# A change to a kernel

A Trainium2 kernel in raw Bass. Each change is traced through the code before it is run; then its result is given, and at the end why.

## The inputs

From the reference program:

~~~python
D_MODEL = 2048
BATCH = 1
SEQ = 256
DEPTH = 1
PLE_DIM = 256
A_HEADS = 16
A_KV_GROUPS = 4
A_REP = A_HEADS // A_KV_GROUPS
HEAD_DIM = 64
A_WIDTH = A_HEADS * HEAD_DIM
A_KV_WIDTH = A_KV_GROUPS * HEAD_DIM
CMP_LEN = 32
CMP_STRIDE = 16
CMP_RATIO = CMP_LEN // CMP_STRIDE
SEL_BLOCK = 64
SEL_TOP_N = 16
WINDOW = 512
Q_BLOCK = 128
FORCE_BONUS = 1000.0
B_WIDTH = D_MODEL // 2
B_GROUPS = 8
B_GROUP_DIM = B_WIDTH // B_GROUPS
B_CHUNK = 128
N_BRANCHES = 2
NEG = -1e30
EPS = 1e-6
IN_SPLITS = [A_WIDTH,
             6 * A_KV_WIDTH,
             3 * A_HEADS,
             A_WIDTH,
             2 * B_WIDTH,
             B_WIDTH,
             N_BRANCHES * D_MODEL]
IN_WIDTH = int(sum(IN_SPLITS))
SPLIT_IDX = [int(c) for c in np.cumsum(IN_SPLITS)[:-1]]
DEPTH_2 = 2
N_META = 16
GRID_W = 64
EPS_2 = 1e-5
N_EVEN = (DEPTH_2 + 1) // 2
N_ODD = DEPTH_2 // 2
SSD_HEAD_DIM = 64
SSD_WIDTH = D_MODEL
SSD_HEADS = SSD_WIDTH // SSD_HEAD_DIM
SSD_GROUPS = 8
SSD_STATE = 128
def setup_inputs(seed=0):
    out = dict(first_inputs(seed))
    for name, value in second_inputs(seed + 1).items():
        if name != "x":
            out[name + "_2"] = value
    return out
def setup_inputs(seed=0):
    import zlib
    import numpy as np
    out = dict(_drawn_inputs(seed))
    spreads = {}
    factors = {'cmp_pe_k': 8.0,
     'cmp_w1_k': 3.673,
     'cmp_w2_k': 3.627,
     'cmp_pe_v': 5.703,
     'ln_v_g': 7.526,
     'ln_v_b': 8.0,
     'sgu_b': 4.974,
     'e_norm_g_2': 3.155,
     'e_conv_b_2': 3.18,
     'e_ssd_norm_g_2': 4.87,
     'e_dw_b_2': 7.323,
     'e_ln_g_2': 8.0,
     'e_ln_b_2': 8.0,
     'o_norm_g_2': 8.0,
     'o_rpb_2': 8.0,
     'final_norm_g_2': 22.166,
     'e_D_2': 37.911}
    for name, (base, spread) in spreads.items():
        noise = np.random.default_rng([zlib.crc32(name.encode()), seed]).standard_normal(out[name].shape)
        drawn = base * np.exp(spread * noise) if base else spread * noise
        out[name] = __import__('jax').numpy.asarray(drawn.astype(out[name].dtype))
    for name, factor in factors.items():
        out[name] = (out[name] * factor).astype(out[name].dtype)
    return out
~~~

## The kernel

This version passes the check below. Parts that the changes do not touch are left out, as marked.

~~~python
from contextlib import ExitStack
import concourse.bass as bass
from concourse import mybir
F = mybir.dt.float32
R = mybir.dt.float32r
ALU = mybir.AluOpType
ACT = mybir.ActivationFunctionType
AX = mybir.AxisListType
ds = bass.ds
P = 128
D = 2048
DT = D // P
S1 = 256
META = 16
T2 = S1 + META
HD = 64
NEG = -1e30
UNITS = 32
HEADS, GROUPS = 16, 4
CMP_LEN, CMP_STRIDE = 32, 16
# ... lines 21 to 23 left out
BW = 1024
BG = 8
EPS1 = 1e-6
SH, SG, SN = 32, 8, 128
K5, K31 = 5, 31
EPS2 = 1e-5
GRID = 64
KH, KWIN = 4, 16
C_GATE = AW + 6 * GROUPS * HD
C_ZA = C_GATE + 3 * HEADS
C_UV = C_ZA + AW
C_ZB = C_UV + 2 * BW
C_MERGE = C_ZB + BW
E_Z, E_XS, E_BC, E_DT = 0, D, 2 * D, 3 * D
# ... lines 38 to 45 stand in the diff
NROW = R_META + META
CH = 2048
RING = 4
SEED = 3
_STREAMS = [("kvc", 1, 4, 2), ("qa", 1, 4, 2), ("qb", 1, 4, 2), ("kvs", 1, 4, 2), ("gate", 0, 1, 1), ("kvw", 1, 4, 2), ("zuz", 8, 32, 16),
# ... lines 51 to 57 left out
        self.name, self.its, self.chunks, self.pairs, self.c0, self.p0 = name, its, chunks, pairs, c0, p0
        self.end = c0 + chunks
        self.ppi = pairs // its if its else pairs
ST = {}
_c = _p = 0
for _n, _i, _k, _q in _STREAMS:
    ST[_n] = Stream(_n, _i, _k, _q, _c, _p)
# ... lines 65 to 70 left out
_SPLITS = [("h1", 4), ("p", 1), ("oa1", 4), ("ob1", 4), ("merged", 4), ("x1", 4), ("h2", 4), ("ya", 4),
           ("yb", 4), ("h3", 4), ("o3", 4)]
SPL = {}
_g = 0
# ... lines 75 to 81 stand in the diff
    for _h in range(2):
        _who = LO_ENGINE.get(_n, "dve")
# ... lines 84 to 87 left out
TMPC = {"gg": 0, "z2": 8}
# ... lines 89 to 91 left out
    def do(self, ins):
        ins.then_inc(self.sem, 1)
        self.n += 1
    def sync(self, back=0):
        self.eng.wait_ge(self.sem, self.n - back)
def build(nc, A, out):
    with ExitStack() as ctx:
# ... lines 99 to 101 left out
        def S(name):
            if name not in sems:
                sems[name] = ctx.enter_context(nc.semaphore(name))
            return sems[name]
# ... lines 106 to 108 left out
        MH = sb("op_hi", [P, DT, T2], R)
        ML = sb("op_lo", [P, DT, T2], R)
        RES = sb("residual", [P, DT, T2])
        PC = sb("param_cols", [P, DT, NROW])
        ident = sb("ident", [P, P])
# ... lines 114 to 116 left out
        rstd = sb("rstd", [P, T2])
        ms = sb("ms", [P, T2])
        slopes = sb("slopes", [P, HEADS])
        nslopes = sb("nslopes", [P, HEADS])
        gates = sb("gates", [P, 2, 3 * HEADS])
        small = sb("small", [P, 64])
        Dcol = sb("d_cols", [P, DT])
        AN = 20352
        arena = sb("arena", [P, AN])
        ps = ctx.enter_context(nc.psum_tensor("ps", [P, 8, 512], F))
        def ar(off, *dims):
            n = 1
            for d in dims:
                n *= d
            assert off + n <= AN, (off, dims)
            v = arena[:, off:off + n]
            if len(dims) == 1:
                return v
            names = "abcd"[:len(dims)]
# ... lines 136 to 142 stand in the diff
        KX = ar(6144, 4, S1)
        SOb = ar(9856, 2, 2, S1)
# ... lines 145 to 147 left out
        W1 = [ar(6144, CMP_LEN, P), ar(10240, CMP_LEN, P)]
        W2 = [ar(5120, P), ar(5248, P)]
        peT = ar(5376, 2, CMP_LEN)
# ... lines 151 to 175 left out
        GA = ar(2048, 16, S1)
# ... lines 177 to 183 left out
        XBC = ar(4352, 32, T2)
# ... lines 185 to 210 left out
        YRS = ar(19444, T2)
# ... lines 212 to 226 left out
        bias_dram = nc.dram_tensor("bias_by_column", [SH, GRID, 7, GRID], F, kind="Internal").ap()
        cum_dram = nc.dram_tensor("cum_rows", [2 * SH, T2], F, kind="Internal").ap()
# ... lines 229 to 251 left out
        acc_free = S("acc_free")
        src_ready, mh_ready, ml_ready = S("src_ready"), S("mh_ready"), S("ml_ready")
# ... lines 254 to 300 left out
        def halves(eng, kind, c):
            for n in range(2):
                if kind == "act":
                    split_hi(eng, c, n)
                else:
                    split_lo(eng, kind, c, n)
# ... lines 307 to 321 left out
        def multiply(pe, s, i, n, NT, off=0, tile0=0, need=None):
# ... lines 323 to 344 left out
        def stream_pe(pe, name, NT=S1, off=0, tile0=0, need=None, lo=0, hi=None):
            s = ST[name]
            for i in range(lo, s.chunks if hi is None else hi):
                for n in range(2):
                    multiply(pe, s, i, n, NT, off, tile0, need)
# ... lines 350 to 367 left out
        def split_op_act(act, name, src, hi, per, free_at=0, only=None):
            g0, n = SPL[name]
            if free_at:
                act.wait_ge(half_done, 2 * free_at)
            for g in range(n) if only is None else [only]:
                act.wait_ge(src_ready, g0 + g + 1)
                nc.scalar.activation(hi(g), src(g), ACT.Copy).then_inc(mh_ready, 1)
        def split_op_dve(dve, name, src, hi, lo, g):
# ... lines 376 to 386 stand in the diff
                if by_group is not None:
                    act.wait_ge(by_group, g + 1)
                if e or g >= 2:
                    act.wait_ge(norm_sqfree, 4 * e + g - 1)
                nc.scalar.activation(SQX[:, g % 2, :, 0:NT], src(g), ACT.Square).then_inc(norm_sq, 1)
            act.wait_ge(norm_ms, e + 1)
            nc.scalar.activation(rstd[:, 0:NT], ms[:, 0:NT], ACT.Sqrt).then_inc(norm_rt, 1)
        def norm_pe(pe, name, NT, bank=4):
            e = NORM[name]
            for g in range(4):
                pe.wait_ge(norm_half, 4 * e + g + 1)
                for t in range(2):
                    mm = nc.tensor.matmul(ps[:, bank, 0:NT], ones[:, :], SQX[:, g % 2, t, 0:NT],
                                          start=(g == 0 and t == 0), stop=(g == 3 and t == 1))
                mm.then_inc(norm_sqfree, 1)
        def norm_dve(dve, v, name, NT, eps, bank=4, width=D):
            e = NORM[name]
            for g in range(4):
                dve.wait_ge(norm_sq, 4 * e + g + 1)
                nc.vector.tensor_tensor(SQX[:, g % 2, 0:2, 0:NT], SQX[:, g % 2, 0:2, 0:NT], SQX[:, g % 2, 2:4, 0:NT],
                                        ALU.add).then_inc(norm_half, 1)
            dve.wait_ge(norm_sqfree, 4 * e + 4)
            nc.vector.tensor_scalar(ms[:, 0:NT], ps[:, bank, 0:NT], 1.0 / width, eps, ALU.mult,
                                    ALU.add).then_inc(norm_ms, 1)
            dve.wait_ge(norm_rt, e + 1)
            v.do(nc.vector.reciprocal(rstd[:, 0:NT], rstd[:, 0:NT]))
            v.sync()
        def apply_dve(dve, v, name, src, row, NT, off=0, dst=None):
            g0, _ = SPL[name]
            at = (lambda g: SQX[:, g % 2, :, 0:NT]) if dst is None else dst
            for g in range(5):
                if g < 4:
                    if g >= 2 and dst is None:
                        dve.wait_ge(ml_ready, g0 + g - 1)
                    for t in range(4):
                        ins = nc.vector.scalar_tensor_tensor(
                            out=at(g)[:, t, :], in0=src(g)[:, t, :], scalar=PC[:, 4 * g + t, row:row + 1],
                            in1=rstd[:, 0:NT], op0=ALU.mult, op1=ALU.mult)
                    ins.then_inc(src_ready, 1)
                if g >= 1:
                    split_op_dve(dve, name, at, op(MH, NT), op(ML, NT), g - 1)
        sq_done, sq_used, sq_total = S("sq_done"), S("sq_used"), S("sq_total")
        def hi_scaled(act, name, src, row, g, free_at):
# ... lines 430 to 435 left out
            ins.then_inc(mh_ready, 1)
        def lo_scaled(dve, name, src, row, g):
            g0, _ = SPL[name]
            dve.wait_ge(mh_ready, g0 + g + 1)
            for t in range(4 * g, 4 * g + 4):
                x = src(t)
                NT = x.shape[-1]
                ins = nc.vector.scalar_tensor_tensor(out=ML[:, t, 0:NT], in0=x, scalar=PC[:, t, row:row + 1],
                                                     in1=MH[:, t, 0:NT].bitcast(F), op0=ALU.mult, op1=ALU.subtract)
            ins.then_inc(ml_ready, 1)
        def square_pair(act, e, j, src):
            if j >= 3:
                act.wait_ge(sq_used, 7 * e + j - 2)
            nc.scalar.activation(SQZ[:, 0 if j == 0 else 1 + j % 2, :, 0:src.shape[-1]], src, ACT.Square).then_inc(sq_done, 1)
        def sum_pair(dve, e, j, NT):
# ... lines 451 to 453 left out
            nc.vector.tensor_tensor(SQZ[:, 0, :, 0:NT], SQZ[:, 0, :, 0:NT], SQZ[:, 1 + j % 2, :, 0:NT], ALU.add).then_inc(sq_used, 1)
# ... lines 455 to 457 left out
                mm = nc.tensor.matmul(ps[:, bank, 0:NT], ones[:, :], SQZ[:, 0, k, 0:NT], start=(k == 0), stop=(k == 1))
            mm.then_inc(sq_total, 1)
# ... lines 460 to 479 stand in the diff
            load_chunk(sp_eng, s, 0, raw[s.c0 % RING][:, 0:DT * 48].rearrange("p (t n) -> p t n", t=DT),
                       W_in[:, :, C_GATE:C_ZA])
# ... lines 482 to 499 left out
            def load_rows(G):
                for hp in range(2):
                    sp_eng.wait_ge(S("rows_used"), G * 4 + (2 * hp - 2 + SEED))
                    src = bass.AP(cum_dram.tensor, G * (4 * T2) + hp * 2 * T2,
# ... lines 504 to 508 left out
            def load_bias(H):
                e = H % 6
                sp_eng.wait_ge(S("bias_used"), max(0, 2 * (H // 2) - 4) + SEED)
                for r in range(2):
                    row = KH - 1 - r
                    src = bass.AP(bias_dram.tensor, H * (GRID * 7 * GRID) + row * GRID,
# ... lines 515 to 535 left out
        def _(pool):
            g = Steps(pool, S("pool_step"))
            def side(name):
                stream_side(pool, "pool", name)
            def one(name, chunks=1):
                for i in range(chunks):
                    halves(pool, "pool", ST[name].c0 + i + 2)
            def diag(t, cmp, step):
                nc.gpsimd.affine_select(out=t[:, :], in_=ones[:, :], compare_op=cmp, fill=0.0, base=0,
                                        pattern=[[step, P]], channel_multiplier=-step).then_inc(S("consts_ready"), 1)
            g.do(nc.gpsimd.memset(ones[:, :], 1.0))
            g.sync()
# ... lines 548 to 571 stand in the diff
            g.do(nc.gpsimd.iota(dmi[:, 0:P], pattern=[[-1, P]], base=0, channel_multiplier=1))
            g.do(nc.gpsimd.iota(dmi[:, P:384], pattern=[[-1, S1]], base=P, channel_multiplier=1))
# ... lines 574 to 592 left out
            pool.sem_inc(S("masks_ready"), 1)
            pool.wait_ge(S("hid_summed"), 2)
            for half in range(2):
                ins = nc.gpsimd.memset(VCB[half], 0.0)
            ins.then_inc(S("vcb_zeroed"), 1)
            side("qb")
# ... lines 599 to 604 stand in the diff
            for n in ("upa", "upb", "out1", "pgate", "gv"):
                side(n)
            one("dt")
            for n in ("gg", "xs", "bc", "zb2", "z2", "oa", "ob", "v"):
                side(n)
            pool.wait_ge(S("bias_stored"), 7 * 16)
            pool.wait_ge(ml_ready, sum(SPL["h3"]))
# ... lines 612 to 623 left out
            pool.sem_inc(S("bias_used"), SEED)
# ... lines 625 to 633 left out
        def _(act):
            a = Steps(act, S("act_step"))
            def side(name, evac=None, **kw):
                stream_side(act, "act", name, evac, **kw)
# ... lines 638 to 647 left out
            def via_tmp(fn, name, NT):
                def evac(j, par):
                    if TMPC[name] + j >= 2:
# ... lines 651 to 682 stand in the diff
            side("qb", copy_to(qkvT[:, 4:8], ACT.Copy, S1, scale=HD ** -0.5))
            silu_hidden(1)
            side("kvs", copy_to(qkvT[:, 12:16], ACT.Copy, S1))
# ... lines 686 to 691 left out
            for h in range(HEADS):
                r = NC * (h % 8)
                nc.scalar.dma_start(VCB[h // 8][r:r + NC, (h % 8) * HD:(h % 8 + 1) * HD],
                                    VCN[0:NC, (h // 4) * HD:(h // 4 + 1) * HD]).then_inc(S("vcb_landed"), 16)
            act.wait_ge(S("cmp_shifted"), 1)
            nc.scalar.activation(Pc, Pc, ACT.Exp).then_inc(S("cmp_exp"), 1)
            def kvw_extra(i):
                if i == 2:
                    act.wait_ge(S("pct_psum"), 1)
                    nc.scalar.activation(PcT[0:120], ps[0:120, 6, :].rearrange("p (a b n) -> p a b n", a=2, b=2),
                                         ACT.Copy).then_inc(S("pct_ready"), 1)
# ... lines 703 to 709 left out
            def attn_exp(U):
                b, n = U % 2, P * (U % 4 // 2 + 1)
                act.wait_ge(S("a_negmax"), U + 1)
                for h in range(2):
                    ins = nc.scalar.activation(SOb[:, b, h, 0:n], SOb[:, b, h, 0:n], ACT.Exp, bias=small[:, 2 * b + h:2 * b + h + 1],
                                               accum_out=small[:, 8 + 2 * b + h:9 + 2 * b + h])
# ... lines 716 to 731 left out
            nc.scalar.dma_start(WS, A["sgu_w"][0].rearrange("g t s -> t g s")).then_inc(S("ws_landed"), 16)
# ... lines 733 to 736 left out
            for m in range(mg.chunks):
# ... lines 738 to 741 left out
                if m % 2 == 1:
# ... lines 743 to 745 left out
                    nc.scalar.activation(dst, ps[:, pairof((mg.p0 + j) % 2), 0:S1],
                                         ACT.Copy if j < 8 else ACT.Sigmoid).then_inc(acc_free, 1)
# ... lines 748 to 753 left out
                if m == 3:
                    nc.scalar.activation(ZB, ZB, ACT.Silu).then_inc(S("zb_silu"), 1)
# ... lines 756 to 763 stand in the diff
                if m == 9:
                    for i in range(4):
                        act.wait_ge(S("vn_psum"), i + 1)
                        nc.scalar.activation(VN[:, i // 2, 4 * (i % 2):4 * (i % 2) + 4, :],
                                             ps[:, 4 + i, :].rearrange("p (a n) -> p a n", a=4), ACT.Copy).then_inc(S("vn_ready"), 1)
# ... lines 769 to 773 left out
            for i in range(2):
                for j in range(4 * i, 4 * i + 4):
                    act.wait_ge(S("ple_psum"), j + 1)
                    nc.scalar.activation(PLEb[:, 2 * j:2 * j + 2, :], ps[:, pairof((s.p0 + j) % 2), 0:S1], ACT.Copy).then_inc(acc_free, 1)
# ... lines 778 to 823 left out
            for half in range(2):
                bc = XBC[:, 16 + 8 * half:24 + 8 * half, :]
# ... lines 826 to 857 left out
            nc.scalar.dma_start(TAB[0:SH, :, 48:48 + 31], A["o_rpb_2"][0][:, KH:KH + 7, :]).then_inc(S("tab_landed"), 16)
            def ya_square(j):
                act.wait_ge(S("tmp_used"), TMPC["z2"] + j + 1)
# ... lines 861 to 873 left out
            ya_hi(3, ST["z2"].end)
# ... lines 875 to 877 left out
            for row in range(7):
                nc.scalar.dma_start(bias_dram[:, :, row, :], bass.AP(tab_dram.tensor, row * P + GRID - 1,
                                                                     [[7 * P, SH], [-1, GRID], [1, GRID]])).then_inc(S("bias_stored"), 16)
# ... lines 881 to 888 stand in the diff
                        act.wait_ge(norm_sqfree, 4 * cf + g - 1)
                        nc.scalar.activation(SQX[:, g % 2, :, :], op(GU, T2)(g), ACT.Square).then_inc(norm_sq, 1)
                if i == 5:
                    act.wait_ge(norm_ms, cf + 1)
                    nc.scalar.activation(rstd[:, :], ms[:, :], ACT.Sqrt).then_inc(norm_rt, 1)
# ... lines 894 to 921 left out
            def vo_copies(tq):
                for kt in range(3):
                    i = 3 * tq + kt
                    act.wait_ge(S("vo_psum"), i + 1)
                    n = P if kt < 2 else META
                    nc.scalar.activation(VO[0:n, kt, 512 * tq:512 * tq + 512], ps[0:n, 4 + i % 4, :],
# ... lines 928 to 935 stand in the diff
            kq, z3 = ST["kq"], ST["z3"]
            def soft_exp(U):
                b = U % 2
                act.wait_ge(S("n_negmax"), U + 1)
                for e in range(2):
                    ins = nc.scalar.activation(SO[:, b, e, :], SO[:, b, e, :], ACT.Exp, bias=small[:, 16 + 2 * b + e:17 + 2 * b + e],
                                               accum_out=small[:, 20 + 2 * b + e:21 + 2 * b + e])
                ins.then_inc(S("n_exp"), 1)
            def pt_copies(U):
# ... lines 945 to 947 left out
                nc.scalar.activation(PT2[0:META], ps[0:META, 7, 0:S1].rearrange("p (e n) -> p e n", e=2), ACT.Copy).then_inc(S("n_pt"), 1)
# ... lines 949 to 978 left out
        def _(dve):
            v = Steps(dve, S("dve_step"))
            V = nc.vector
            def side(name, evac=None, **kw):
                stream_side(dve, "dve", name, evac, **kw)
            def one(name, chunks=1):
                for i in range(chunks):
                    halves(dve, "dve", ST[name].c0 + i + 2)
            def tl(j, base=0):
                return slice(base + 2 * j, base + 2 * j + 2)
            v.do(V.memset(small[:, :], 0.0))
# ... lines 990 to 1009 stand in the diff
                    dve.wait_ge(S("hid_summed"), 1)
                for half in range(2):
                    src = qkvT[:, 8 + 2 * j + half, :]
# ... lines 1013 to 1024 stand in the diff
                for half in range(2):
                    ins = V.tensor_scalar(KCD[HD * half:HD * (half + 1), gg, :],
                                          ps[o:o + HD, 5, NC * (gg // 2):NC * (gg // 2 + 1)], 1.0, None, ALU.mult)
# ... lines 1028 to 1043 left out
            V.tensor_tensor(Pc3, Pc3, cmx.unsqueeze(2).to_broadcast([P, 32, NC]), ALU.subtract).then_inc(S("cmp_shifted"), 1)
            def swap_halves(br, t):
                src = qkvT[:, 12 + 4 * br + t, :]
                V.tensor_copy(KX[0:HD, 2 * br + t, :], src[HD:P])
                V.tensor_copy(KX[HD:P, 2 * br + t, :], src[0:HD]).then_inc(S("kx_ready"), 1)
# ... lines 1049 to 1072 left out
            def attn_soft(U):
# ... lines 1074 to 1077 left out
                for h in range(2):
                    H = 2 * (U // 4) + h
# ... lines 1080 to 1084 left out
            def attn_norm(U):
                b, qb, branch = U % 2, U % 4 // 2, U % 2
# ... lines 1087 to 1095 left out
            def attn_take(U):
                i, qb = U // 4, U % 4 // 2
                dve.wait_ge(S("a_pv"), U + 1)
                at = P * (U % 4 // 2)
                V.tensor_copy(OA[:, i, P * qb:P * qb + P], ps[:, 7, at:at + P]).then_inc(S("a_acc"), 1)
# ... lines 1101 to 1111 left out
            for m in range(mg.chunks):
# ... lines 1113 to 1118 left out
                if m == 2:
                    dve.wait_ge(S("v_sum"), 1)
                    v.do(V.tensor_scalar(ms[:, 0:S1], ps[:, 4, 0:S1], 1.0 / BW, None, ALU.mult))
                    v.sync()
# ... lines 1123 to 1131 stand in the diff
                    for t in range(8):
                        v.do(V.scalar_tensor_tensor(out=Vv[:, t, :], in0=Vv[:, t, :], scalar=PC[:, t, R_LNV:R_LNV + 1],
                                                    in1=rstd[:, 0:S1], op0=ALU.mult, op1=ALU.mult))
# ... lines 1135 to 1138 left out
                if m == 8:
                    v.sync()
                    for t in range(8):
                        V.tensor_scalar(Vv[:, t, :], Vv[:, t, :], PC[:, 8 + t, R_LNV:R_LNV + 1], None, ALU.add).then_inc(S("v_normed"), 1)
# ... lines 1143 to 1169 left out
            def up_a(j, par):
                g_ = GA[:, tl(j), :]
# ... lines 1172 to 1282 left out
            def conv31(tile, part):
# ... lines 1284 to 1296 left out
                for n in range(cuts[part], cuts[part + 1]):
                    d = taps[n] - mid
                    lo, hi = max(0, -d), T2 - max(0, d)
# ... lines 1300 to 1322 left out
            def conv5(name, half):
                def evac(j, par):
# ... lines 1325 to 1330 left out
                    for tap in (0, 1, 3, 4):
                        d = tap - 2
                        lo, hi = max(0, -d), T2 - max(0, d)
# ... lines 1334 to 1343 left out
            side("xs", conv5("xs", 0), extra=conv_tile(4))
# ... lines 1345 to 1349 left out
            side("bc", conv5("bc", 1), extra=conv_tile(8))
# ... lines 1351 to 1383 left out
            for it in range(SG // 2):
                for gg in range(2):
# ... lines 1386 to 1388 left out
                    def masked_cb(cols):
                        for d, st, lo, hi, at in cols:
                            n = P if st < 2 else META
                            dlo, dn = P * st, n
                            src = ps[0:n, (6, 7, 5)[st], :]
# ... lines 1394 to 1418 left out
            def z2_times(j, par):
                times(XS, "z2", T2)(j, par)
                if j % 2 == 1:
                    dve.wait_ge(S("tmp_used"), TMPC["z2"] + j + 1)
                    dve.sem_inc(src_ready, 1)
# ... lines 1424 to 1429 left out
            side("z2", z2_times, extra=conv_tile(12), pre=z2_pre)
# ... lines 1431 to 1433 left out
            ya_lo(3)
            v.sync()
# ... lines 1436 to 1443 stand in the diff
                V.tensor_tensor(YT, ps[:, pairof(par), 0:T2], YRS.unsqueeze(1).to_broadcast([P, 2, T2]), ALU.mult).then_inc(acc_free, 1)
                dve.wait_ge(acc_free, ST["oa"].p0 + j + 1)
                r = RES[:, tl(j), 0:T2]
                v.do(V.tensor_tensor(r, r, YT, ALU.add))
                v.sync()
            cf = NORM["cf"]
            def cf_half(g):
                dve.wait_ge(norm_sq, 4 * cf + g + 1)
                V.tensor_tensor(SQX[:, g % 2, 0:2, :], SQX[:, g % 2, 0:2, :], SQX[:, g % 2, 2:4, :],
                                ALU.add).then_inc(norm_half, 1)
            def cf_steps(i):
# ... lines 1455 to 1460 left out
                if i in (1, 2):
                    for gq in (2 * i - 2, 2 * i - 1):
                        gu = op(GU, T2)(gq)
                        V.tensor_tensor(gu, gu, ms[:, :].unsqueeze(1).to_broadcast([P, 4, T2]), ALU.subtract).then_inc(S("cf_centred"), 1)
# ... lines 1465 to 1498 left out
            def ob_add(j, par):
                add_res(T2)(j, par)
                if j % 2 == 1:
                    dve.wait_ge(acc_free, ST["ob"].p0 + j + 1)
                    dve.sem_inc(src_ready, 1)
# ... lines 1504 to 1512 left out
            h3_lo(2)
            h3_lo(3)
# ... lines 1515 to 1522 stand in the diff
                V.scalar_tensor_tensor(out=dst[:, tl(j), 0:NT], in0=ps[:, pairof(p % 2), 0:NT], scalar=by,
                                       in1=rstd[:, off:off + NT].unsqueeze(1).to_broadcast([P, 2, NT]),
# ... lines 1525 to 1527 left out
            side("v", v_evac, extra=odd_scale)
# ... lines 1529 to 1539 left out
            def soft(U):
# ... lines 1541 to 1545 left out
                V.tensor_tensor(SO[:, b], BIAS[:, p:p + 2, qt, :], ps[:, 4:6, 0:T2], ALU.add).then_inc(S("bias_used"), 1)
# ... lines 1547 to 1574 left out
            def gate_o(i):
# ... lines 1576 to 1578 left out
                if i % 2 == 1:
                    dve.wait_ge(S("o_gated"), i + 1)
                    dve.sem_inc(src_ready, 1)
# ... lines 1582 to 1596 left out
            dve.sem_inc(S("odd_done"), 8)
            norm_dve(dve, v, "fin2", S1, EPS2)
            for t in range(DT):
                V.scalar_tensor_tensor(out=XF[:, t, :], in0=RES[:, t, META:T2], scalar=PC[:, t, R_FNORM:R_FNORM + 1],
                                       in1=rstd[:, 0:S1], op0=ALU.mult, op1=ALU.mult).then_inc(S("xf_ready"), 1)
            for i in range(8):
                dve.wait_ge(S("out_psum"), i + 1)
                V.tensor_copy(onat[:, i % 2, 512 * (i // 2):512 * (i // 2) + 512], ps[:, 4 + i % 4, :]).then_inc(S("out_ready"), 1)
        @block.tensor
# ... lines 1606 to 1637 stand in the diff
            T.matmul(ps[:, 5, 0:2 * NC], W2[0], hid.rearrange("p a n -> p (a n)"), start=True, stop=True).then_inc(S("kc_psum"), 1)
            hidden(1)
            stream_pe(pe, "kvs")
            pe.wait_ge(S("hid_ready"), 2)
            pe.wait_ge(S("kcd_ready"), 1)
            for a_ in range(2):
# ... lines 1644 to 1677 left out
            def a_scores(U):
                i, qb, branch = U // 4, U % 4 // 2, U % 2
# ... lines 1680 to 1690 left out
            def a_sums(U):
                i, qb, branch = U // 4, U % 4 // 2, U % 2
# ... lines 1693 to 1709 left out
            for U in range(UNITS):
                b, blocks = U % 2, U % 4 // 2 + 1
# ... lines 1712 to 1845 left out
            cf = NORM["cf"]
# ... lines 1847 to 1952 left out
~~~

## The check

Each version is built for the chip and then run in the instruction-level simulator with its race detector on. The run must end, and the outputs must be finite and agree with the reference within bounds. A version can fail by a data race, a semaphore race, a deadlock, NaN or inf, wrong values, a read of memory that it has not written, or a refusal by the build. The simulator fills memory that was never written with NaN and refuses most reads of bytes that still belong to an earlier tile.

## Change 1, to the kernel above

~~~diff
--- before.py
+++ after.py
@@ -38,8 +38,8 @@
 E_ZB = E_DT + 2 * SH
 E_GV = E_ZB + D
 E_GG = E_GV + D
-(R_NORM, R_FINAL, R_ENORM, R_SSD, R_ONORM, R_FNORM, R_LNG, R_LNB, R_DWB, R_LNV) = range(10)
-R_DW = 10
+(R_FINAL, R_ENORM, R_SSD, R_ONORM, R_FNORM, R_LNG, R_LNB, R_DWB, R_LNV) = range(9)
+R_DW = 9
 R_CW = R_DW + K31
 R_CB = R_CW + 2 * K5
 R_META = R_CB + 2
@@ -75,7 +75,7 @@
 for _n, _k in _SPLITS:
     SPL[_n] = (_g, _k)
     _g += _k
-LO_ENGINE = {"gg": "pool", "xs": "pool", "bc": "pool", "z2": "pool"}
+LO_ENGINE = {"kvc": "pool", "gg": "pool", "xs": "pool", "bc": "pool", "z2": "pool"}
 LO = []
 _done = {"dve": 0, "pool": 0}
 for _n in STREAM_OF:
@@ -136,7 +136,9 @@
             kw = {names[i]: dims[i] for i in range(len(dims))}
             return v.rearrange(f"p ({' '.join(names)}) -> p {' '.join(names)}", **kw)
         SQX = ar(16724, 2, 4, T2)
-        xnat = ar(0, 2, D)
+        xnat = ar(14336, 2, D)
+        hnat = ar(0, 2, D)
+        NGB = RES[:, 0:8, 0:S1]
         PR = ar(11392, D)
         qkvT = ar(0, 20, S1)
         Vn = ar(5120, 2, 2, S1)
@@ -376,11 +378,14 @@
             g0, n = SPL[name]
             dve.wait_ge(mh_ready, g0 + g + 1)
             nc.vector.tensor_tensor(lo(g), src(g), hi(g).bitcast(F), ALU.subtract).then_inc(ml_ready, 1)
+        def h1_psum(g):
+            b = 4 + 2 * (g % 2)
+            return ps[:, b:b + 2, :].rearrange("p b (a n) -> p (b a) n", a=2)
         def op(t, NT, n=4, tile0=0, off=0):
             return lambda g: t[:, tile0 + n * g:tile0 + n * (g + 1), off:off + NT]
         norm_sq, norm_sqfree = S("norm_sq"), S("norm_sqfree")
         norm_half, norm_ms, norm_rt = S("norm_half"), S("norm_ms"), S("norm_rt")
-        NORM = {n: i for i, n in enumerate(["h1", "fin1", "h2", "cf", "fin2"])}
+        NORM = {n: i for i, n in enumerate(["fin1", "h2", "cf", "fin2"])}
         def norm_act(act, name, src, NT, by_group=None):
             e = NORM[name]
             for g in range(4):
@@ -460,20 +465,8 @@
         block = ctx.enter_context(nc.Block())
         @block.sync
         def _(sp_eng):
-            nc.sync.dma_start(xnat, A["x"][0].rearrange("(t p) n -> p t n", p=P)).then_inc(S("x_landed"), 16)
-            rows = [("norm_g", R_NORM), ("e_norm_g_2", R_ENORM), ("e_ssd_norm_g_2", R_SSD),
-                    ("o_norm_g_2", R_ONORM), ("e_ln_g_2", R_LNG), ("e_ln_b_2", R_LNB), ("e_dw_b_2", R_DWB)]
-            srcs = [(A[n], r, 1) for n, r in rows]
-            srcs += [(A["final_g"].rearrange("(a n) -> a n", a=1), R_FINAL, 1),
-                     (A["final_norm_g_2"].rearrange("(a n) -> a n", a=1), R_FNORM, 1),
-                     (A["e_dw_w_2"][0], R_DW, K31),
-                     (A["e_conv_w_2"][0].rearrange("k (h n) -> (k h) n", h=2), R_CW, 2 * K5),
-                     (A["e_conv_b_2"].rearrange("a (h n) -> (a h) n", h=2), R_CB, 2),
-                     (A["meta_tokens_2"], R_META, META)]
-            for src, r, n in srcs:
-                nc.sync.dma_start(PR[r:r + n, :], src).then_inc(S("params_landed"), 16)
-            nc.sync.dma_start(PR[R_LNV:R_LNV + 1, 0:BW], A["ln_v_g"]).then_inc(S("params_landed"), 16)
-            nc.sync.dma_start(PR[R_LNV:R_LNV + 1, BW:D], A["ln_v_b"]).then_inc(S("params_landed"), 16)
+            for tt in range(2):
+                nc.sync.dma_start(xnat[:, tt], A["x"][0, P * tt:P * tt + P, :]).then_inc(S("x_landed"), 16)
             for n in ("kvc", "qa", "qb", "kvs"):
                 load_stream(sp_eng, n)
             s = ST["gate"]
@@ -548,24 +541,43 @@
             diag(ident, ALU.is_equal, 1)
             diag(triF, ALU.is_ge, 1)
             diag(triB, ALU.is_ge, -1)
+            rows = [("e_norm_g_2", R_ENORM), ("e_ssd_norm_g_2", R_SSD),
+                    ("o_norm_g_2", R_ONORM), ("e_ln_g_2", R_LNG), ("e_ln_b_2", R_LNB), ("e_dw_b_2", R_DWB)]
+            srcs = [(A[n], r, 1) for n, r in rows]
+            srcs += [(A["final_g"].rearrange("(a n) -> a n", a=1), R_FINAL, 1),
+                     (A["final_norm_g_2"].rearrange("(a n) -> a n", a=1), R_FNORM, 1),
+                     (A["e_dw_w_2"][0], R_DW, K31),
+                     (A["e_conv_w_2"][0].rearrange("k (h n) -> (k h) n", h=2), R_CW, 2 * K5),
+                     (A["e_conv_b_2"].rearrange("a (h n) -> (a h) n", h=2), R_CB, 2),
+                     (A["meta_tokens_2"], R_META, META)]
+            for src, r, n in srcs:
+                nc.gpsimd.dma_start(PR[r:r + n, :], src).then_inc(S("params_landed"), 16)
+            nc.gpsimd.dma_start(PR[R_LNV:R_LNV + 1, 0:BW], A["ln_v_g"]).then_inc(S("params_landed"), 16)
+            nc.gpsimd.dma_start(PR[R_LNV:R_LNV + 1, BW:D], A["ln_v_b"]).then_inc(S("params_landed"), 16)
+            halves(pool, "pool", 0)
+            halves(pool, "pool", 1)
+            side("kvc")
             for h in range(HEADS):
                 sl = 2.0 ** (-8.0 * (h + 1) / HEADS)
                 nc.gpsimd.memset(slopes[:, h:h + 1], sl)
-                ins = nc.gpsimd.memset(nslopes[:, h:h + 1], -sl)
-            ins.then_inc(S("slopes_ready"), 1)
-            def zero_w1(j):
+                nc.gpsimd.memset(nslopes[:, h:h + 1], -sl)
+            def load_w1(j):
+                nm = "kv"[j]
                 g.do(nc.gpsimd.memset(W1[j], 0.0))
                 g.do(nc.gpsimd.memset(W2[j], 0.0))
                 g.sync()
-                pool.sem_inc(S("w1_zeroed"), 1)
-            zero_w1(0)
-            halves(pool, "pool", 0)
-            halves(pool, "pool", 1)
+                for half in range(2):
+                    o = slice(HD * half, HD * (half + 1))
+                    nc.gpsimd.dma_start(W1[j][o, :, HD * half:HD * (half + 1)],
+                                        A[f"cmp_w1_{nm}"][0].rearrange("l d e -> d l e")).then_inc(S(f"w1_landed_{nm}"), 16)
+                    nc.gpsimd.dma_start(W2[j][o, HD * half:HD * (half + 1)], A[f"cmp_w2_{nm}"][0]).then_inc(S(f"w1_landed_{nm}"), 16)
+                    nc.gpsimd.dma_start(peT[o, j, :], A[f"cmp_pe_{nm}"][0].rearrange("l d -> d l"),
+                                        allow_slow_non_contiguous=True).then_inc(S(f"w1_landed_{nm}"), 16)
+            load_w1(0)
             pool.wait_ge(S("pc_ready"), 4)
-            zero_w1(1)
-            side("kvc")
+            load_w1(1)
             side("qa")
-            pool.wait_ge(ml_ready, sum(SPL["h1"]))
+            pool.wait_ge(S("xT_copied"), 8)
             dci = dc_i.bitcast(mybir.dt.int32).rearrange("p (a n) -> p a n", a=2)
             g.do(nc.gpsimd.iota(dci, pattern=[[P, 2], [-CMP_STRIDE, NC]], base=-(CMP_LEN - 1), channel_multiplier=1))
             dmi = DMi.bitcast(mybir.dt.int32)
@@ -599,6 +611,9 @@
             side("kvs")
             one("gate")
             side("kvw")
+            for half in range(2):
+                src = bass.AP(A["e_D_2"].tensor, half, [[0, HD], [2, DT]])
+                nc.gpsimd.dma_start(Dcol[HD * half:HD * (half + 1), :], src, allow_slow_non_contiguous=True).then_inc(S("d_landed"), 16)
             for n in ("zuz", "merge"):
                 side(n)
             one("ple", 2)
@@ -651,32 +666,24 @@
                         act.wait_ge(S("tmp_used"), TMPC[name] + j - 1)
                     nc.scalar.activation(TMP[:, par, :, 0:NT], ps[:, pairof(par), 0:NT], fn).then_inc(acc_free, 1)
                 return evac
-            for half in range(2):
-                src = bass.AP(A["e_D_2"].tensor, half, [[0, HD], [2, DT]])
-                nc.scalar.dma_start(Dcol[HD * half:HD * (half + 1), :], src, allow_slow_non_contiguous=True).then_inc(S("d_landed"), 16)
+            nc.scalar.dma_start(NGB, bass.AP(A["norm_g"].tensor, 0, [[0, P], [S1, 8], [1, S1]])).then_inc(S("norm_g_landed"), 16)
+            for tt in range(2):
+                act.wait_ge(S("x_landed"), 16 * tt + 16)
+                nc.scalar.activation(hnat[:, tt], xnat[:, tt], ACT.Square, accum_out=ms[:, tt:tt + 1]).then_inc(S("x_squared"), 1)
+                act.wait_ge(S("factor_ms"), tt + 1)
+                nc.scalar.activation(rstd[:, tt:tt + 1], ms[:, 2 + tt:3 + tt], ACT.Sqrt).then_inc(S("factor_rt"), 1)
             halves(act, "act", 0)
-            halves(act, "act", 1)
-            def load_w1(j):
-                act.wait_ge(S("w1_zeroed"), j + 1)
-                nm = "kv"[j]
-                for half in range(2):
-                    o = slice(HD * half, HD * (half + 1))
-                    nc.scalar.dma_start(W1[j][o, :, HD * half:HD * (half + 1)],
-                                        A[f"cmp_w1_{nm}"][0].rearrange("l d e -> d l e")).then_inc(S(f"w1_landed_{nm}"), 16)
-                    nc.scalar.dma_start(W2[j][o, HD * half:HD * (half + 1)], A[f"cmp_w2_{nm}"][0]).then_inc(S(f"w1_landed_{nm}"), 16)
-                    nc.scalar.dma_start(peT[o, j, :], A[f"cmp_pe_{nm}"][0].rearrange("l d -> d l"),
-                                        allow_slow_non_contiguous=True).then_inc(S(f"w1_landed_{nm}"), 16)
             def silu_hidden(j):
                 act.wait_ge(S("hid_summed"), j + 1)
                 if j:
                     act.wait_ge(S("kc_psum"), 1)
                 nc.scalar.activation(hid, ps[:, 4, 0:2 * NC].rearrange("p (a n) -> p a n", a=2),
                                      ACT.Silu).then_inc(S("hid_ready"), 1)
-            act.wait_ge(S("xT_copied"), 8)
-            norm_act(act, "h1", op(RES, S1, off=META), S1)
-            split_op_act(act, "h1", lambda gg: SQX[:, gg % 2, :, 0:S1], op(MH, S1), 4)
-            load_w1(0)
-            load_w1(1)
+            for g_ in range(4):
+                if g_ == 2:
+                    halves(act, "act", 1)
+                act.wait_ge(S("h1_psum"), g_ + 1)
+                nc.scalar.activation(op(MH, S1)(g_), h1_psum(g_), ACT.Copy).then_inc(mh_ready, 1)
             side("kvc", copy_to(qkvT[:, 8:12], ACT.Copy, S1))
             side("qa", copy_to(qkvT[:, 0:4], ACT.Copy, S1, scale=HD ** -0.5))
             silu_hidden(0)
@@ -756,8 +763,8 @@
                     act.wait_ge(S("v_centred"), 1)
                     nc.scalar.activation(SQv, Vv, ACT.Square).then_inc(S("v_sq"), 1)
                 if m == 5:
-                    act.wait_ge(S("v_ms"), 1)
-                    nc.scalar.activation(rstd[:, 0:S1], ms[:, 0:S1], ACT.Sqrt).then_inc(S("v_rt"), 1)
+                    act.wait_ge(S("factor_ms"), 3)
+                    nc.scalar.activation(rstd[:, 0:S1], ms[:, 0:S1], ACT.Sqrt).then_inc(S("factor_rt"), 1)
                 if m == 6:
                     act.wait_ge(S("wst_psum"), 2)
                     nc.scalar.dma_start(pnat, A["p"][0, 0].rearrange("(t p) n -> p t n", p=P)).then_inc(S("p_landed"), 16)
@@ -881,8 +888,8 @@
             cf = NORM["cf"]
             def cf_steps(i):
                 if i == 0:
-                    act.wait_ge(S("ya_ms"), 1)
-                    nc.scalar.activation(YRS, YRS, ACT.Sqrt).then_inc(S("ya_rt"), 1)
+                    act.wait_ge(S("factor_ms"), 4)
+                    nc.scalar.activation(YRS, YRS, ACT.Sqrt).then_inc(S("factor_rt"), 1)
                 if i in (1, 3):
                     for g in (i - 1, i):
                         act.wait_ge(S("cf_centred"), g + 1)
@@ -928,8 +935,8 @@
                                          ACT.Copy).then_inc(S("vo_ready"), 1)
             def v_extra(i):
                 if i == 0:
-                    act.wait_ge(S("h3_ms"), 1)
-                    nc.scalar.activation(rstd[:, :], ms[:, :], ACT.Sqrt).then_inc(S("h3_rt"), 1)
+                    act.wait_ge(S("factor_ms"), 5)
+                    nc.scalar.activation(rstd[:, :], ms[:, :], ACT.Sqrt).then_inc(S("factor_rt"), 1)
                 if i in (4, 8, 12):
                     vo_copies(i // 4 - 1)
             side("v", extra=v_extra)
@@ -990,20 +997,46 @@
             v.sync()
             for n in ("n_acc", "rows_used"):
                 dve.sem_inc(S(n), SEED)
-            halves(dve, "dve", 0)
-            halves(dve, "dve", 1)
-            for i in range(8):
-                dve.wait_ge(S("xT_psum"), i + 1)
-                V.tensor_copy(RES[:, 2 * i:2 * i + 2, META:T2],
-                              ps[:, 4 + i % 4, :].rearrange("p (a n) -> p a n", a=2)).then_inc(S("xT_copied"), 1)
-            for i in range(4):
-                dve.wait_ge(S("pc_psum"), i + 1)
-                V.tensor_copy(PC[:, 4 * i:4 * i + 4, :],
-                              ps[:, 4 + i, 0:4 * NROW].rearrange("p (a n) -> p a n", a=4)).then_inc(S("pc_ready"), 1)
-            dve.wait_ge(S("pc_ready"), 4)
-            V.tensor_copy(RES[:, :, 0:META], PC[:, :, R_META:NROW]).then_inc(S("meta_ready"), 1)
-            norm_dve(dve, v, "h1", S1, EPS1)
-            apply_dve(dve, v, "h1", op(RES, S1, off=META), R_NORM, S1)
+            def h1_scale(tt, g_):
+                ins = V.scalar_tensor_tensor(out=hnat[:, tt, 512 * g_:512 * g_ + 512].rearrange("p (a n) -> p a n", a=2),
+                                       in0=xnat[:, tt, 512 * g_:512 * g_ + 512].rearrange("p (a n) -> p a n", a=2),
+                                       scalar=rstd[:, 2 + tt:3 + tt], in1=NGB[:, 2 * g_:2 * g_ + 2, :],
+                                       op0=ALU.mult, op1=ALU.mult)
+                if tt:
+                    ins.then_inc(src_ready, 1)
+            def h1_lo(g_):
+                dve.wait_ge(mh_ready, g_ + 1)
+                V.tensor_tensor(op(ML, S1)(g_), h1_psum(g_), op(MH, S1)(g_).bitcast(F), ALU.subtract).then_inc(ml_ready, 1)
+            for tt in range(2):
+                dve.wait_ge(S("x_squared"), tt + 1)
+                V.tensor_scalar(ms[:, 2 + tt:3 + tt], ms[:, tt:tt + 1], 1.0 / D, EPS1, ALU.mult, ALU.add).then_inc(S("factor_ms"), 1)
+                dve.wait_ge(S("factor_rt"), tt + 1)
+                v.do(V.reciprocal(rstd[:, 2 + tt:3 + tt], rstd[:, tt:tt + 1]))
+                v.sync()
+                if tt == 0:
+                    dve.wait_ge(S("norm_g_landed"), 16)
+                    for g_ in range(4):
+                        h1_scale(0, g_)
+            h1_scale(1, 0)
+            h1_scale(1, 1)
+            h1_lo(0)
+            h1_scale(1, 2)
+            h1_lo(1)
+            h1_scale(1, 3)
+            h1_lo(2)
+            h1_lo(3)
+            def raw_x(i):
+                for k in {1: range(0, 4), 2: range(4, 8)}.get(i, ()):
+                    dve.wait_ge(S("xT_psum"), k + 1)
+                    V.tensor_copy(RES[:, 2 * k:2 * k + 2, META:T2],
+                                  ps[:, 4 + k % 4, :].rearrange("p (a n) -> p a n", a=2)).then_inc(S("xT_copied"), 1)
+                if i == 3:
+                    for k in range(4):
+                        dve.wait_ge(S("pc_psum"), k + 1)
+                        V.tensor_copy(PC[:, 4 * k:4 * k + 4, :],
+                                      ps[:, 4 + k, 0:4 * NROW].rearrange("p (a n) -> p a n", a=4)).then_inc(S("pc_ready"), 1)
+                    dve.wait_ge(S("pc_ready"), 4)
+                    V.tensor_copy(RES[:, :, 0:META], PC[:, :, R_META:NROW])
             def blocks(j):
                 dve.wait_ge(S(f"w1_landed_{'kv'[j]}"), 96)
                 if j:
@@ -1013,12 +1046,16 @@
                     win = bass.AP(src.tensor, src.offset, [src.ap[0], [CMP_STRIDE, NC], [1, CMP_LEN]])
                     ins = V.tensor_tensor(KB[:, half], win, peT[:, j:j + 1, :].to_broadcast([P, NC, CMP_LEN]), ALU.add)
                 ins.then_inc(S("kb_ready"), 1)
-            side("kvc")
-            dve.wait_ge(acc_free, ST["qa"].p0)
-            blocks(0)
-            side("qa")
-            blocks(1)
-            side("qb")
+            def key_blocks(i):
+                if i == 2:
+                    dve.wait_ge(acc_free, ST["qa"].p0)
+                    blocks(0)
+            def value_blocks(i):
+                if i == 0:
+                    blocks(1)
+            side("kvc", extra=raw_x)
+            side("qa", extra=key_blocks)
+            side("qb", extra=value_blocks)
             dve.wait_ge(S("kc_psum"), 1)
             for gg in range(GROUPS):
                 o = HD * (gg % 2)
@@ -1123,9 +1160,9 @@
                     V.tensor_tensor(Vv, Vv, ms[:, 0:S1].unsqueeze(1).to_broadcast([P, 8, S1]), ALU.subtract).then_inc(S("v_centred"), 1)
                 if m == 4:
                     dve.wait_ge(S("v_var"), 1)
-                    V.tensor_scalar(ms[:, 0:S1], ps[:, 5, 0:S1], 1.0 / BW, EPS1, ALU.mult, ALU.add).then_inc(S("v_ms"), 1)
+                    V.tensor_scalar(ms[:, 0:S1], ps[:, 5, 0:S1], 1.0 / BW, EPS1, ALU.mult, ALU.add).then_inc(S("factor_ms"), 1)
                 if m == 5:
-                    dve.wait_ge(S("v_rt"), 1)
+                    dve.wait_ge(S("factor_rt"), 3)
                     v.do(V.reciprocal(rstd[:, 0:S1], rstd[:, 0:S1]))
                 if m == 6:
                     v.sync()
@@ -1436,8 +1473,8 @@
             dve.sem_inc(S("conv31_done"), 1)
             def ya_scale():
                 dve.wait_ge(sq_total, 1)
-                V.tensor_scalar(YRS, ps[:, 4, 0:T2], 1.0 / D, EPS2, ALU.mult, ALU.add).then_inc(S("ya_ms"), 1)
-                dve.wait_ge(S("ya_rt"), 1)
+                V.tensor_scalar(YRS, ps[:, 4, 0:T2], 1.0 / D, EPS2, ALU.mult, ALU.add).then_inc(S("factor_ms"), 1)
+                dve.wait_ge(S("factor_rt"), 4)
                 v.do(V.reciprocal(YRS, YRS))
                 v.sync()
             def oa_add(j, par):
@@ -1515,8 +1552,8 @@
             def odd_scale(i):
                 if i == 0:
                     dve.wait_ge(sq_total, 2)
-                    V.tensor_scalar(ms[:, :], ps[:, 4, 0:T2], 1.0 / D, EPS2, ALU.mult, ALU.add).then_inc(S("h3_ms"), 1)
-                    dve.wait_ge(S("h3_rt"), 1)
+                    V.tensor_scalar(ms[:, :], ps[:, 4, 0:T2], 1.0 / D, EPS2, ALU.mult, ALU.add).then_inc(S("factor_ms"), 1)
+                    dve.wait_ge(S("factor_rt"), 5)
                     v.do(V.reciprocal(rstd[:, :], rstd[:, :]))
                     v.sync()
             def scaled(dst, j, p, off, NT, by=1.0):
@@ -1606,32 +1643,42 @@
         def _(pe):
             T = nc.tensor
             pe.wait_ge(S("consts_ready"), 3)
-            pe.wait_ge(S("x_landed"), 16)
-            for i in range(8):
-                if i >= 4:
-                    pe.wait_ge(S("xT_copied"), i - 3)
-                for k in range(2):
+            for g in range(4):
+                pe.wait_ge(src_ready, g + 1)
+                if g >= 2:
+                    pe.wait_ge(ml_ready, g - 1)
+                for k in range(4):
                     for tt in range(2):
-                        mm = T.transpose(ps[:, 4 + i % 4, 256 * k + P * tt:256 * k + P * tt + P],
-                                         xnat[:, tt, (2 * i + k) * P:(2 * i + k + 1) * P], ident[:, :])
-                mm.then_inc(S("xT_psum"), 1)
-            pe.wait_ge(S("params_landed"), 15 * 16)
-            for i in range(4):
-                pe.wait_ge(S("xT_copied"), 5 + i)
-                for k in range(4):
-                    mm = T.transpose(ps[:, 4 + i, NROW * k:NROW * (k + 1)], PR[0:NROW, (4 * i + k) * P:(4 * i + k + 1) * P],
-                                     ident[0:NROW, 0:NROW])
-                mm.then_inc(S("pc_psum"), 1)
-            pe.wait_ge(S("pc_ready"), 4)
-            norm_pe(pe, "h1", S1)
+                        mm = T.transpose(h1_psum(g)[:, k, P * tt:P * tt + P], hnat[:, tt, (4 * g + k) * P:(4 * g + k + 1) * P], ident[:, :])
+                mm.then_inc(S("h1_psum"), 1)
+            def raw_x(i):
+                for k in {1: range(0, 4), 2: range(4, 8)}.get(i, ()):
+                    if k >= 4:
+                        pe.wait_ge(S("xT_copied"), k - 3)
+                    for a_ in range(2):
+                        for tt in range(2):
+                            mm = T.transpose(ps[:, 4 + k % 4, 256 * a_ + P * tt:256 * a_ + P * tt + P],
+                                             xnat[:, tt, (2 * k + a_) * P:(2 * k + a_ + 1) * P], ident[:, :])
+                    mm.then_inc(S("xT_psum"), 1)
+                if i == 3:
+                    pe.wait_ge(S("params_landed"), 14 * 16)
+                    for k in range(4):
+                        pe.wait_ge(S("xT_copied"), 5 + k)
+                        for a_ in range(4):
+                            mm = T.transpose(ps[:, 4 + k, NROW * a_:NROW * (a_ + 1)], PR[0:NROW, (4 * k + a_) * P:(4 * k + a_ + 1) * P],
+                                             ident[0:NROW, 0:NROW])
+                        mm.then_inc(S("pc_psum"), 1)
             def hidden(j):
                 pe.wait_ge(S("kb_ready"), j + 1)
                 for l in range(CMP_LEN):
                     mm = T.matmul(ps[:, 4, 0:2 * NC].rearrange("p (a n) -> p a n", a=2), W1[j][:, l, :], KB[:, :, :, l],
                                   start=(l == 0), stop=(l == CMP_LEN - 1))
                 mm.then_inc(S("hid_summed"), 1)
-            stream_pe(pe, "kvc", need="h1")
+            for i in range(4):
+                stream_pe(pe, "kvc", need="h1", lo=i, hi=i + 1)
+                raw_x(i)
             stream_pe(pe, "qa")
+            pe.wait_ge(S("pc_ready"), 4)
             hidden(0)
             stream_pe(pe, "qb")
             pe.wait_ge(S("hid_ready"), 1)
~~~

### Trace

**Step 1. The hunks in order.**
- R_NORM goes. The rows become 0..8, with DW 9..39, CW 40..49, CB 50..51, META 52..67, so NROW is 68.
- The low parts of kvc move to Pool.
- xnat is now arena 14336..18432. hnat is 0..4096. NGB aliases `RES[:, 0:8, 0:S1]`.
- `h1_psum(g)` uses banks 4,5 or 6,7. NORM loses h1, so every index drops by one.
- SP: x arrives in two DMAs, both on x_landed. The parameter DMAs leave SP.
- Pool: it gains the parameter DMAs, the kvc work and load_w1, loses slopes_ready and w1_zeroed, and swaps its ml_ready wait for xT_copied 8. The Dcol DMAs move here.
- ACT: NGB DMA, Square with accumulator, Sqrt, then MH copies from PSUM. factor_ms/factor_rt replace v_, ya_ and h3_ names.
- DVE: scaling into hnat, h1_lo, raw_x, and the key and value blocks as extras. meta_ready goes.
- PE: transposes of hnat, then raw_x between kvc chunks, then a pc_ready wait.

**Step 2. Parameter rows and counts.** srcs holds 6 + 2 + 4 = 12, plus two LNV halves: 14 DMAs. PE waits `14 * 16`. Rows 0..67 are all written. A transpose group fills 4*68 = 272 of 512 columns, and `ident[0:NROW, 0:NROW]` is 68 square. The total closes every increment.

**Step 3. x_landed.** SP issues for tt=0 and tt=1, with nothing between:
`nc.sync.dma_start(xnat[:, tt], ...).then_inc(S("x_landed"), 16)`.
ACT reads after `act.wait_ge(S("x_landed"), 16 * tt + 16)`. For tt=0 the threshold is 16, while up to 32 increments may be arriving. Can the second DMA supply part of those 16? The Trainium skill's page on DMA says each engine posts its own +1, that completion is not FIFO per issuing engine, and that a shared semaphore can pass a partial threshold before the first transfer has fully landed. With eight engines finished on both transfers, the value is 16 while part of tile 0 is absent. ACT then squares `xnat[:, 0]` from unfinished bytes. Nothing on SP waits between the two issues, and no other wait guards tile 0. The tt=1 wait at 32 is the total and is sound. This stays open as a fault: a wait that increments of two transfers can meet.

**Step 4. Statistics.** Square writes `hnat[:, tt]` and `ms[:, tt]`, then x_squared tt+1. DVE waits, writes `ms[:, 2+tt]` and raises factor_ms to 1, then 2. ACT waits tt+1 and writes `rstd[:, tt]`. DVE's reciprocal goes to column 2+tt and `v.sync()` follows before it serves as scalar. h1_scale overwrites hnat after x_squared. NGB column 256a+n of group g is feature 512g+256a+n, which matches, and `norm_g_landed` 16 guards one DMA only. Closed.

**Step 5. factor counters.** DVE alone raises factor_ms: 1, 2, v 3, ya 4, h3 5. ACT alone raises factor_rt in the same order. The waits are 3, 4 and 5. Each names its own increment.

**Step 6. h1 through PSUM.** DVE order: scale(1,0), scale(1,1), lo(0), scale(1,2), lo(1), scale(1,3), lo(2), lo(3). PE g=0 and g=1 need src_ready 1 and 2. g=2 needs src_ready 3 and ml_ready 1, and lo(0) waits for ACT's mh_ready 1, so both readers have left banks 4,5. g=3 needs ml_ready 2 for banks 6,7. Tile 0's scales carry no increment but precede the signalled tile 1 scales on a strict FIFO queue. Four mh_ready and four ml_ready match `("h1", 4)`. `h1_lo` has one PSUM input and an SBUF output, which is legal.

**Step 7. raw_x.** After chunk 1, PE writes banks 4..7 for k=0..3. Before that the `need="h1"` stream has consumed ML (the wait itself is in left-out lines), so h1_lo(3) is over. After chunk 2, k=4..7 wait xT_copied 1..4. After chunk 3, parameter transposes wait 5..8. DVE's copies into RES overwrite NGB only after its last scale, which PE consumed before producing xT_psum. PE's read of xnat follows src_ready, hence ACT's wait at 32.

**Step 8. Is there a cycle?** Pool does `halves` 0, 1 and `side("kvc")` before waiting on pc_ready, so kvc low parts do not depend on pc_ready. DVE extra 3 waits pc_psum, which needs PE chunk 3 only. If halves precede the extra, DVE's chunk 4 work needs PE's chunk 2, issued before raw_x(2). Key blocks run at qa trip 2, needing Pool's load_w1(0). Value blocks need hid_summed 1, and `hidden(0)` needs kb_ready 1 and pc_ready 4. No cycle in the printed lines.

**Step 9. Arena.** The kvc output lands in qkvT tiles 8..11, words 2048..3072, inside hnat. ACT has waited h1_psum 4 before `side("kvc"`, so the transposes are finished. W1[0] is 6144..10240, clear of PR at 11392. W1[1] ends at 14336, where xnat begins, and its memset follows pc_ready 4, so PR is free. SQX overlaps xnat, but its next use is fin1, much later than raw_x. KB and dc_i sit in left-out lines; their writers follow xT_copied 8.

**Step 10. Removed signals.** w1_zeroed lost both its increments and its printed wait, and w1_landed still totals 6*16 = 96 per kind. slopes_ready and meta_ready have no printed waiter; any would be in left-out lines. d_landed keeps 32. Hidden(0) overwriting bank 4 is closed by PE's `pe.wait_ge(S("pc_ready"), 4)`.

**Step 11. Forecast.** Counts, banks and aliases close. The remaining item is x_landed: the partial threshold 16 with two unordered transfers on one semaphore. The kernel elsewhere gives separate names `w1_landed_k` and `w1_landed_v` to transfers that are waited for separately, and the printed waits on shared DMA semaphores are totals. A semaphore race at ACT's first wait is therefore the forecast. It would be met before the stale data shows as values. The main doubt is whether the checker treats two transfers issued in succession on SP as ordered, in which case the version passes.

Verdict before the run: it fails with a semaphore race (chance of passing: 42 in 100).

### Result

The version failed with a semaphore race.

~~~text
SemaphoreRace: Activation (I-1374) waits for semaphore $120 x_landed >= 16, which can be met by SP (I-52) (incremented it to 16) and also by SP (I-53) (incremented it to 32): on hardware the wait may pass after either.
~~~

## Trying a fix

Step 3 found this fault: I-52 and I-53 are SP's DMAs for tiles 0 and 1, and the Activation wait I-1374 for `x_landed >= 16` can count either's increments. Each tile needs its own semaphore. No other printed DMA semaphore has this partial wait.

~~~diff
--- before.py
+++ after.py
@@ -467,5 +467,5 @@
         def _(sp_eng):
             for tt in range(2):
-                nc.sync.dma_start(xnat[:, tt], A["x"][0, P * tt:P * tt + P, :]).then_inc(S("x_landed"), 16)
+                nc.sync.dma_start(xnat[:, tt], A["x"][0, P * tt:P * tt + P, :]).then_inc(S(f"x_landed_{tt}"), 16)
             for n in ("kvc", "qa", "qb", "kvs"):
                 load_stream(sp_eng, n)
@@ -669,5 +669,5 @@
             nc.scalar.dma_start(NGB, bass.AP(A["norm_g"].tensor, 0, [[0, P], [S1, 8], [1, S1]])).then_inc(S("norm_g_landed"), 16)
             for tt in range(2):
-                act.wait_ge(S("x_landed"), 16 * tt + 16)
+                act.wait_ge(S(f"x_landed_{tt}"), 16)
                 nc.scalar.activation(hnat[:, tt], xnat[:, tt], ACT.Square, accum_out=ms[:, tt:tt + 1]).then_inc(S("x_squared"), 1)
                 act.wait_ge(S("factor_ms"), tt + 1)
~~~

Each wait for 16 now equals the whole total of one DMA, so neither transfer can stand in for the other. PE's reads of `xnat` still follow both waits through `x_squared` and `src_ready`. One more semaphore is used, while the change removed more names than it added. The remaining risk is a second fault that the first one hid, likely in left-out lines around the arena or the removed signals. Chance of passing: 83 in 100.

The patched version passed the check.

The run confirms the patch: the race message is gone and the patched version passes the simulator check; it was not run on a chip. The patch cures the fault. Each wait of 16 is now the whole total of one DMA, and no order is added. Tile 0's square can still start before tile 1 has landed, so the change keeps its overlap; the cost is one more semaphore. The risk that the forecast placed in left-out lines did not show in this run.

## Why change 1 failed

The rule is in the Trainium skill's page on DMA: each engine posts its own +1, so two DMAs in flight must not share a semaphore for a partial threshold. Before the change, one DMA filled all of `xnat` and PE waited for its full 16, so the split introduced the ambiguity. By that page a chip could square stale bytes of tile 0; no chip run shows this (not run).

The trace in hindsight. The right cause was reached. Step 3 decided it, by setting the threshold of 16 against two unordered increments of 16. Recounting gives 14 parameter DMAs, NROW 68, 96 per w1_landed name and factor thresholds 3, 4 and 5. Step 11's doubt, whether the checker orders two transfers issued in succession on SP, is settled for the increments of these two on one semaphore: it does not order them. Step 8's statement that `pc_psum` needs PE chunk 3 only is incomplete: the parameter transposes also wait for `params_landed` and for `xT_copied` 5 to 8. Pool issues the parameter DMAs before its first `halves`, and DVE's own extra 2 gives the copies, so these waits close no cycle. The PE `need="h1"` wait in step 7, the prefetch order in step 8, the KB placement in step 9 and unseen waiters in step 10 rested on left-out lines. The patched version keeps all of those lines and passes the simulator check, which reports no fault there.

To carry over. When several DMAs share a semaphore, as after one DMA is split, check every wait below their combined total: unless an earlier transfer is waited for before the next is issued, each piece waited for separately needs its own semaphore.
